# Gate products spread over the drain iterations of the attention loops, and the wait for copied logits moved inside the merge

A Trainium2 kernel in raw Bass, reviewed for correctness before it was run.

## The reference

~~~python
import jax, jax.numpy as jnp
from jax import lax
import numpy as np
D_MODEL = 1024
BATCH = 1
SEQ = 512
DEPTH = 2
GRID_W = 64
CTX_LEN = 256
EPS = 1e-6
ROPE_BASE = 10000.0
Q_BLOCK = 128
NEG_INF = -1e30
A_HEADS = 4
A_NOPE = 128
A_ROPE = 64
A_V = 128
A_Q_RANK = 256
A_KV_RANK = 128
B_HEADS = 8
B_KV_HEADS = 2
B_HD = 64
WINDOW = 128
C_HEADS = 4
C_DK = 64
C_DV = 128
C_DECAY_RANK = 16
C_DECAY_TEMP = 16.0
C_CHUNK = 64
D_HEADS = 4
D_KV_HEADS = 2
D_HD = 128
N_BRANCH = 4
BRANCH_W = 512
D_FF = 4 * D_MODEL
A_COLS = A_Q_RANK + A_KV_RANK + A_ROPE
B_COLS = (B_HEADS + 2 * B_KV_HEADS) * B_HD
C_COLS = 2 * C_HEADS * C_DK + 2 * C_HEADS * C_DV + 2 * C_DECAY_RANK
D_COLS = (D_HEADS + 2 * D_KV_HEADS) * D_HD
GATE_COLS = N_BRANCH * D_MODEL
IN_SPLITS = (A_COLS, B_COLS, C_COLS, D_COLS, GATE_COLS)
IN_COLS = A_COLS + B_COLS + C_COLS + D_COLS + GATE_COLS
kernel_name = 'hybrid_parallel_mixer_flow_block'
def rmsnorm(x, w):
    xf = x.astype(jnp.float32)
    y = xf * lax.rsqrt(jnp.mean(xf * xf, axis=-1, keepdims=True) + EPS)
    return (y * w.astype(jnp.float32)).astype(x.dtype)
def modulate(h, shift, scale):
    return h * (1 + scale) + shift
def split_cols(t, sizes):
    return jnp.split(t, [int(s) for s in np.cumsum(sizes)[:-1]], axis=-1)
def to_heads(t, n, d):
    b, l, _ = t.shape
    return t.reshape(b, l, n, d).transpose(0, 2, 1, 3)
def from_heads(t):
    b, h, l, d = t.shape
    return t.transpose(0, 2, 1, 3).reshape(b, l, h * d)
def rope_1d(x, pos):
    half = x.shape[-1] // 2
    inv = ROPE_BASE ** (-jnp.arange(half, dtype=jnp.float32) / half)
    ang = pos.astype(jnp.float32)[:, None] * inv[None, :]
    cos = jnp.cos(ang).astype(x.dtype)
    sin = jnp.sin(ang).astype(x.dtype)
    x1, x2 = x[..., :half], x[..., half:]
    return jnp.concatenate([x1 * cos - x2 * sin, x1 * sin + x2 * cos], axis=-1)
def rope_2d(x, rows, cols):
    half = x.shape[-1] // 2
    return jnp.concatenate([rope_1d(x[..., :half], rows), rope_1d(x[..., half:], cols)], axis=-1)
def dense_block_attention(q, k, v, scale):
    b, hk, g, l, dk = q.shape
    nb = l // Q_BLOCK
    qb = q.reshape(b, hk, g, nb, Q_BLOCK, dk).transpose(3, 0, 1, 2, 4, 5)
    def one_block(qi):
        s = jnp.einsum('bhgqd,bhkd->bhgqk', qi, k).astype(jnp.float32) * scale
        p = jax.nn.softmax(s, axis=-1).astype(v.dtype)
        return jnp.einsum('bhgqk,bhkd->bhgqd', p, v)
    o = lax.map(one_block, qb)
    return o.transpose(1, 2, 3, 0, 4, 5).reshape(b, hk, g, l, v.shape[-1])
def mla_mixer(p_lat, p_ctx, q_norm_w, w_uq, kv_norm_w, w_ukv, rows, cols, need_ctx):
    def project(p, rope):
        c_q, c_kv, k_rope = split_cols(p, [A_Q_RANK, A_KV_RANK, A_ROPE])
        q = to_heads(rmsnorm(c_q, q_norm_w) @ w_uq, A_HEADS, A_NOPE + A_ROPE)
        kv = to_heads(rmsnorm(c_kv, kv_norm_w) @ w_ukv, A_HEADS, A_NOPE + A_V)
        q_nope, q_rope = q[..., :A_NOPE], q[..., A_NOPE:]
        k_nope, v = kv[..., :A_NOPE], kv[..., A_NOPE:]
        k_rope = k_rope[:, None]
        if rope:
            q_rope = rope_2d(q_rope, rows, cols)
            k_rope = rope_2d(k_rope, rows, cols)
        k_rope = jnp.broadcast_to(k_rope, k_nope.shape[:-1] + (A_ROPE,))
        q = jnp.concatenate([q_nope, q_rope], axis=-1)[:, :, None]
        k = jnp.concatenate([k_nope, k_rope], axis=-1)
        return q, k, v
    scale = (A_NOPE + A_ROPE) ** -0.5
    q, k, v = project(p_lat, True)
    qc, kc, vc = project(p_ctx, False)
    y = dense_block_attention(q, jnp.concatenate([kc, k], axis=2), jnp.concatenate([vc, v], axis=2), scale)
    y_lat = from_heads(y[:, :, 0])
    y_ctx = from_heads(dense_block_attention(qc, kc, vc, scale)[:, :, 0]) if need_ctx else None
    return y_lat, y_ctx
def window_sink_mixer(p_lat, p_ctx, sink, rows, cols, need_ctx):
    g = B_HEADS // B_KV_HEADS
    scale = B_HD ** -0.5
    def project(p, rope):
        q, k, v = split_cols(p, [B_HEADS * B_HD, B_KV_HEADS * B_HD, B_KV_HEADS * B_HD])
        q, k, v = to_heads(q, B_HEADS, B_HD), to_heads(k, B_KV_HEADS, B_HD), to_heads(v, B_KV_HEADS, B_HD)
        if rope:
            q, k = rope_2d(q, rows, cols), rope_2d(k, rows, cols)
        b, _, l, _ = q.shape
        return q.reshape(b, B_KV_HEADS, g, l, B_HD), k, v
    q, k, v = project(p_lat, True)
    qc, kc, vc = project(p_ctx, False)
    sink_f = sink.astype(jnp.float32).reshape(B_KV_HEADS, g)
    n_ctx = kc.shape[2]
    b, hk, _, t, d = q.shape
    nb = t // Q_BLOCK
    qb = q.reshape(b, hk, g, nb, Q_BLOCK, d)
    def bands(z):
        zp = jnp.pad(z, ((0, 0), (0, 0), (Q_BLOCK, Q_BLOCK), (0, 0)))
        return jnp.concatenate(
            [zp[:, :, j * Q_BLOCK: j * Q_BLOCK + t].reshape(b, hk, nb, Q_BLOCK, d) for j in range(3)], axis=3)
    kb, vb = bands(k), bands(v)
    qpos = jnp.arange(nb)[:, None] * Q_BLOCK + jnp.arange(Q_BLOCK)[None, :]
    kpos = jnp.arange(nb)[:, None] * Q_BLOCK - Q_BLOCK + jnp.arange(3 * Q_BLOCK)[None, :]
    valid = ((kpos[:, None, :] >= 0) & (kpos[:, None, :] < t)
             & (jnp.abs(qpos[:, :, None] - kpos[:, None, :]) <= WINDOW))
    s_loc = jnp.where(valid, jnp.einsum('bhgnqd,bhnkd->bhgnqk', qb, kb).astype(jnp.float32) * scale, NEG_INF)
    s_ctx = jnp.einsum('bhgnqd,bhcd->bhgnqc', qb, kc).astype(jnp.float32) * scale
    s_sink = jnp.broadcast_to(sink_f[None, :, :, None, None, None], s_loc.shape[:-1] + (1,))
    pr = jax.nn.softmax(jnp.concatenate([s_ctx, s_loc, s_sink], axis=-1), axis=-1).astype(v.dtype)
    o = (jnp.einsum('bhgnqc,bhcd->bhgnqd', pr[..., :n_ctx], vc)
         + jnp.einsum('bhgnqk,bhnkd->bhgnqd', pr[..., n_ctx:n_ctx + 3 * Q_BLOCK], vb))
    y_lat = from_heads(o.reshape(b, hk * g, t, d))
    if need_ctx:
        s = jnp.einsum('bhgqd,bhcd->bhgqc', qc, kc).astype(jnp.float32) * scale
        s_sink_c = jnp.broadcast_to(sink_f[None, :, :, None, None], s.shape[:-1] + (1,))
        pc = jax.nn.softmax(jnp.concatenate([s, s_sink_c], axis=-1), axis=-1)[..., :-1].astype(vc.dtype)
        oc = jnp.einsum('bhgqc,bhcd->bhgqd', pc, vc)
        y_ctx = from_heads(oc.reshape(b, hk * g, n_ctx, d))
    else:
        y_ctx = None
    return y_lat, y_ctx
def gla_chunk_scan(q, k, v, log_a, s0, with_out):
    b, h, t, dk = q.shape
    dv = v.shape[-1]
    n = t // C_CHUNK
    def chunks(z):
        return z.astype(jnp.float32).reshape(b, h, n, C_CHUNK, z.shape[-1]).transpose(2, 0, 1, 3, 4)
    lower_tri = jnp.tril(jnp.ones((C_CHUNK, C_CHUNK), dtype=bool))[:, :, None]
    def body(state, inp):
        qi, ki, vi, lai = inp
        cum = jnp.cumsum(lai, axis=2)
        last = cum[:, :, -1:, :]
        new_state = (jnp.exp(last[:, :, 0, :])[..., None] * state
                     + jnp.einsum('bhsd,bhse->bhde', ki * jnp.exp(last - cum), vi))
        if not with_out:
            return new_state, None
        o_inter = jnp.einsum('bhtd,bhde->bhte', qi * jnp.exp(cum), state)
        diff = cum[:, :, :, None, :] - cum[:, :, None, :, :]
        decay = jnp.exp(jnp.where(lower_tri, diff, -jnp.inf))
        scores = jnp.einsum('bhtd,bhsd,bhtsd->bhts', qi, ki, decay)
        return new_state, o_inter + jnp.einsum('bhts,bhse->bhte', scores, vi)
    state, o = lax.scan(body, s0, (chunks(q), chunks(k), chunks(v), chunks(log_a)))
    if with_out:
        o = o.transpose(1, 2, 0, 3, 4).reshape(b, h, t, dv)
    return state, o
def gla_mixer(p_lat, p_ctx, w_decay, b_decay, norm_w, need_ctx):
    def project(p):
        q, k, v, r, lr_f, lr_b = split_cols(
            p, [C_HEADS * C_DK, C_HEADS * C_DK, C_HEADS * C_DV, C_HEADS * C_DV, C_DECAY_RANK, C_DECAY_RANK])
        la_f = to_heads(jax.nn.log_sigmoid((lr_f @ w_decay[0] + b_decay[0]).astype(jnp.float32)) / C_DECAY_TEMP,
                        C_HEADS, C_DK)
        la_b = to_heads(jax.nn.log_sigmoid((lr_b @ w_decay[1] + b_decay[1]).astype(jnp.float32)) / C_DECAY_TEMP,
                        C_HEADS, C_DK)
        return (to_heads(q, C_HEADS, C_DK) * C_DK ** -0.5, to_heads(k, C_HEADS, C_DK),
                to_heads(v, C_HEADS, C_DV), r, la_f, la_b)
    q, k, v, r, la_f, la_b = project(p_lat)
    qc, kc, vc, rc, lac_f, lac_b = project(p_ctx)
    def flip(z):
        return z[:, :, ::-1]
    s0 = jnp.zeros((q.shape[0], C_HEADS, C_DK, C_DV), jnp.float32)
    s_cf, o_cf = gla_chunk_scan(qc, kc, vc, lac_f, s0, need_ctx)
    s_cb, o_cb = gla_chunk_scan(flip(qc), flip(kc), flip(vc), flip(lac_b), s0, need_ctx)
    _, o_f = gla_chunk_scan(q, k, v, la_f, s_cf, True)
    _, o_b = gla_chunk_scan(flip(q), flip(k), flip(v), flip(la_b), s_cb, True)
    def readout(o, gate):
        return from_heads(rmsnorm(o.astype(gate.dtype), norm_w)) * jax.nn.silu(gate)
    y_lat = readout(o_f + flip(o_b), r)
    y_ctx = readout(o_cf + flip(o_cb), rc) if need_ctx else None
    return y_lat, y_ctx
def qknorm_gqa_mixer(p_lat, p_ctx, q_norm_w, k_norm_w, rows, cols, need_ctx):
    g = D_HEADS // D_KV_HEADS
    scale = D_HD ** -0.5
    def project(p, rope):
        q, k, v = split_cols(p, [D_HEADS * D_HD, D_KV_HEADS * D_HD, D_KV_HEADS * D_HD])
        q = rmsnorm(to_heads(q, D_HEADS, D_HD), q_norm_w)
        k = rmsnorm(to_heads(k, D_KV_HEADS, D_HD), k_norm_w)
        v = to_heads(v, D_KV_HEADS, D_HD)
        if rope:
            q, k = rope_2d(q, rows, cols), rope_2d(k, rows, cols)
        b, _, l, _ = q.shape
        return q.reshape(b, D_KV_HEADS, g, l, D_HD), k, v
    q, k, v = project(p_lat, True)
    qc, kc, vc = project(p_ctx, False)
    b, _, _, t, _ = q.shape
    y = dense_block_attention(q, jnp.concatenate([kc, k], axis=2), jnp.concatenate([vc, v], axis=2), scale)
    y_lat = from_heads(y.reshape(b, D_HEADS, t, D_HD))
    if need_ctx:
        yc = dense_block_attention(qc, kc, vc, scale)
        y_ctx = from_heads(yc.reshape(b, D_HEADS, kc.shape[2], D_HD))
    else:
        y_ctx = None
    return y_lat, y_ctx
def gated_merge(ys, gate_logits, w_branch, w_o):
    b, l, _ = gate_logits.shape
    gates = jax.nn.sigmoid(gate_logits).reshape(b, l, N_BRANCH, D_MODEL)
    z = jnp.einsum('blnw,nwd->blnd', jnp.stack(ys, axis=2), w_branch)
    return jnp.einsum('blnd,blnd->bld', gates, z) @ w_o
def sqrelu_mlp(h, w1, w2):
    return jnp.square(jax.nn.relu(h @ w1)) @ w2
def setup_inputs(seed: int = 0) -> dict:
    key = jax.random.key(seed)
    ks = jax.random.split(key, 24)
    f32 = jnp.float32
    L, D = DEPTH, D_MODEL
    def nrm(k, shape, scale):
        return jax.random.normal(k, shape, f32) * scale
    def gain(k, shape):
        return 1.0 + 0.05 * jax.random.normal(k, shape, f32)
    return {
        'x': nrm(ks[0], (BATCH, SEQ, D), 1.0),
        'c': nrm(ks[1], (BATCH, D), 1.0),
        'ctx': nrm(ks[2], (BATCH, CTX_LEN, D), 1.0),
        'c_ctx': nrm(ks[3], (D,), 1.0),
        'ada_w': nrm(ks[4], (L, D, 6 * D), 0.5 * D ** -0.5),
        'ada_b': nrm(ks[5], (L, 6 * D), 0.01),
        'norm1_w': gain(ks[6], (L, D)),
        'norm2_w': gain(ks[7], (L, D)),
        'w_in': nrm(ks[8], (L, D, IN_COLS), D ** -0.5),
        'mla_q_norm_w': gain(ks[9], (L, A_Q_RANK)),
        'mla_w_uq': nrm(ks[10], (L, A_Q_RANK, A_HEADS * (A_NOPE + A_ROPE)), A_Q_RANK ** -0.5),
        'mla_kv_norm_w': gain(ks[11], (L, A_KV_RANK)),
        'mla_w_ukv': nrm(ks[12], (L, A_KV_RANK, A_HEADS * (A_NOPE + A_V)), A_KV_RANK ** -0.5),
        'swa_sink': nrm(ks[13], (L, B_HEADS), 1.0),
        'gla_w_decay': nrm(ks[14], (L, 2, C_DECAY_RANK, C_HEADS * C_DK), C_DECAY_RANK ** -0.5),
        'gla_b_decay': nrm(ks[15], (L, 2, C_HEADS * C_DK), 0.01),
        'gla_norm_w': gain(ks[16], (L, C_DV)),
        'gqa_q_norm_w': gain(ks[17], (L, D_HD)),
        'gqa_k_norm_w': gain(ks[18], (L, D_HD)),
        'w_branch': nrm(ks[19], (L, N_BRANCH, BRANCH_W, D), BRANCH_W ** -0.5),
        'w_o': nrm(ks[20], (L, D, D), D ** -0.5),
        'mlp_w1': nrm(ks[21], (L, D, D_FF), D ** -0.5),
        'mlp_w2': nrm(ks[22], (L, D_FF, D), D_FF ** -0.5),
        'final_norm_w': gain(ks[23], (D,)),
    }
def reference(x, c, ctx, c_ctx, ada_w, ada_b, norm1_w, norm2_w, w_in,
              mla_q_norm_w, mla_w_uq, mla_kv_norm_w, mla_w_ukv, swa_sink,
              gla_w_decay, gla_b_decay, gla_norm_w, gqa_q_norm_w, gqa_k_norm_w,
              w_branch, w_o, mlp_w1, mlp_w2, final_norm_w):
    t = x.shape[1]
    ROWS = t // GRID_W
    rows = jnp.repeat(jnp.arange(ROWS), GRID_W)
    cols = jnp.tile(jnp.arange(GRID_W), ROWS)
    xc = ctx
    sc = jax.nn.silu(c)
    scc = jax.nn.silu(c_ctx)
    for l in range(DEPTH):
        need_ctx = l < DEPTH - 1
        mod = jnp.split((sc @ ada_w[l] + ada_b[l])[:, None, :], 6, axis=-1)
        mod_c = jnp.split(scc @ ada_w[l] + ada_b[l], 6, axis=-1)
        h = modulate(rmsnorm(x, norm1_w[l]), mod[0], mod[1])
        hc = modulate(rmsnorm(xc, norm1_w[l]), mod_c[0], mod_c[1])
        p = split_cols(h @ w_in[l], IN_SPLITS)
        pc = split_cols(hc @ w_in[l], IN_SPLITS)
        ya, yca = mla_mixer(p[0], pc[0], mla_q_norm_w[l], mla_w_uq[l], mla_kv_norm_w[l], mla_w_ukv[l],
                            rows, cols, need_ctx)
        yb, ycb = window_sink_mixer(p[1], pc[1], swa_sink[l], rows, cols, need_ctx)
        yg, ycg = gla_mixer(p[2], pc[2], gla_w_decay[l], gla_b_decay[l], gla_norm_w[l], need_ctx)
        yd, ycd = qknorm_gqa_mixer(p[3], pc[3], gqa_q_norm_w[l], gqa_k_norm_w[l], rows, cols, need_ctx)
        x = x + mod[2] * gated_merge([ya, yb, yg, yd], p[4], w_branch[l], w_o[l])
        x = x + mod[5] * sqrelu_mlp(modulate(rmsnorm(x, norm2_w[l]), mod[3], mod[4]), mlp_w1[l], mlp_w2[l])
        if need_ctx:
            xc = xc + mod_c[2] * gated_merge([yca, ycb, ycg, ycd], pc[4], w_branch[l], w_o[l])
            xc = xc + mod_c[5] * sqrelu_mlp(modulate(rmsnorm(xc, norm2_w[l]), mod_c[3], mod_c[4]),
                                            mlp_w1[l], mlp_w2[l])
    return rmsnorm(x, final_norm_w)
_drawn_inputs = setup_inputs
def setup_inputs(seed=0):
    import zlib
    import numpy as np
    out = dict(_drawn_inputs(seed))
    spreads = {}
    factors = {'norm1_w': 3.5,
     'mla_q_norm_w': 8.0,
     'mla_kv_norm_w': 8.0,
     'swa_sink': 64.0,
     'gla_b_decay': 8.0,
     'gla_norm_w': 7.152,
     'gqa_q_norm_w': 8.0,
     'gqa_k_norm_w': 8.0}
    for name, (base, spread) in spreads.items():
        noise = np.random.default_rng([zlib.crc32(name.encode()), seed]).standard_normal(out[name].shape)
        drawn = base * np.exp(spread * noise) if base else spread * noise
        out[name] = __import__('jax').numpy.asarray(drawn.astype(out[name].dtype))
    for name, factor in factors.items():
        out[name] = (out[name] * factor).astype(out[name].dtype)
    return out
~~~

## The kernel before

This version passed the check below.

Parts that the change does not touch are left out, as marked.

~~~python
import numpy as np
import concourse.bass as bass
from concourse import mybir
from contextlib import ExitStack, contextmanager
P = 128
D_MODEL, SEQ, CTX, DEPTH, GRID_W = 1024, 512, 256, 2, 64
T = SEQ + CTX
KT = D_MODEL // P
NB, LB = T // P, SEQ // P
EPS, ROPE_BASE, NEG_INF = 1e-6, 10000.0, -1e30
A_HEADS, A_NOPE, A_ROPE, A_V, A_Q_RANK, A_KV_RANK = 4, 128, 64, 128, 256, 128
B_HEADS, B_KV, B_HD, WINDOW = 8, 2, 64, 128
B_GROUP = B_HEADS // B_KV
C_HEADS, C_DK, C_DV, C_RANK, C_TEMP = 4, 64, 128, 16, 16.0
D_HEADS, D_KV, D_HD = 4, 2, 128
N_BRANCH, BRANCH_W, D_FF = 4, 512, 4096
BK = BRANCH_W // P
FF_GROUPS = D_FF // D_MODEL
LEVELS = (64, 32, 16, 8, 4, 2, 1)
A0 = 0
B0 = A0 + A_Q_RANK + A_KV_RANK + A_ROPE
C_Q = B0 + (B_HEADS + 2 * B_KV) * B_HD
C_K = C_Q + C_HEADS * C_DK
C_V = C_K + C_HEADS * C_DK
C_R = C_V + C_HEADS * C_DV
C_LR = C_R + C_HEADS * C_DV
D0 = C_LR + 2 * C_RANK
G0 = D0 + (D_HEADS + 2 * D_KV) * D_HD
BRANCHES = "CABD"
BRANCH_INDEX = {"A": 0, "B": 1, "C": 2, "D": 3}
ADA_TILES = 6 * D_MODEL // P
ADA_FIRST = 2 * KT
ADA_BOTH, ADA_PER_LOOP = 2 * KT, 12
ADA_LAST = ADA_TILES - ADA_BOTH - ADA_PER_LOOP * (D_FF // D_MODEL - 2)
N_GATE = N_BRANCH * KT
MOD_SHIFT1, MOD_SCALE1, MOD_GATE1, MOD_SHIFT2, MOD_SCALE2, MOD_GATE2 = (KT * n for n in range(6))
PROJ = {
# ... lines 38 to 42 left out
FIRST_PIECES = KT // 2
X_PIECES = 4
GATES_FIRST = 3
SMALL_PIECES = 4
N_PROJ = {b: len(PROJ[b]) for b in BRANCHES}
LEVEL_GATES, WHOLE_GATES = 12, (1, 2)
LATER_GATES = ({"C": LEVEL_GATES + 5 * WHOLE_GATES[0], "A": 3, "B": 8, "D": 4},
               {"C": LEVEL_GATES + 5 * WHOLE_GATES[1], "A": 2, "B": 5, "D": 3})
FIRST_GATE = [{b: sum(n_gates[a] for a in BRANCHES[:n]) for n, b in enumerate(BRANCHES)} for n_gates in LATER_GATES]
COL, N_COLS = {}, 0
# ... lines 53 to 106 left out
def build(nc, w_ada, w8, w_gate, w_merge, xT, cvec, cols_d, small_d, wdec_d, tabs_d, const_d, glamask_d, winmask_d, out):
    f32, f32r, i32 = mybir.dt.float32, mybir.dt.float32r, mybir.dt.int32
    ALU, ACT, AX = mybir.AluOpType, mybir.ActivationFunctionType, mybir.AxisListType
    ctx = ExitStack()
    with ctx:
        ROW, N_ROWS = T * 4, 53
        n_const = 2 * P + 2 + KT * 32 + (2 * SEQ + P) + len(LEVELS) * P + 2 * P + 2 * ADA_TILES + 8 * KT + 2 * N_COLS + 100
        arena_bytes = N_ROWS * ROW + 6 * KT * P * 4 + 2 * KT * P * 4 + T * 4 + 2 * P * 4 + n_const * 4
        ctx.enter_context(nc.sbuf_tensor("arena", [P, arena_bytes // 4], f32))
# ... lines 116 to 120 left out
        R_X, R_H, R_M, R_Y, R_S = 0, KT, 3 * KT, 4 * KT, 5 * KT
        X = rows("X", R_X, KT)
        Hh, Hl = rows("Hh", R_H, KT, f32r), rows("Hl", R_H + KT, KT, f32r)
        Mh, Ml = rows("Mh", R_H, KT, f32r), rows("Ml", R_H + KT, KT, f32r)
        M = rows("M", R_M, KT)
# ... lines 126 to 128 left out
        XS = rows("XS", R_X, KT)
        SS = rows("SS", R_S, N_ROWS - R_S)
        QY = rows("QY", R_Y + BK, BK)
        qq, kk = rows("qq", R_M, C_HEADS), rows("kk", R_M + C_HEADS, C_HEADS)
        misc = SS[:, 12, :]
        V = rows("V", R_X, 4)
# ... lines 135 to 138 left out
        VA = rows("VA", R_S, 4)
# ... lines 140 to 188 left out
        slot = [ctx.enter_context(nc.psum_tensor(f"slot{k}", [P, 1024], f32)) for k in range(4)]
# ... lines 190 to 194 left out
        g_kept = nc.dram_tensor("g_kept", [N_GATE, P, T], f32, kind="Internal").ap()
        cs_kept = nc.dram_tensor("cs_kept", [2, P, KT], f32, kind="Internal").ap()
        x_kept = nc.dram_tensor("x_kept", [P, KT, T], f32, kind="Internal").ap()
        def sig(name, **kw):
            return Signal(ctx.enter_context(nc.semaphore(name)), **kw)
# ... lines 200 to 251 left out
        COPIES = {b: sum({"r": 0, "v": 2}.get(kind, 1) for kind, _ in PROJ[b]) for b in BRANCHES}
        B_SPLITS = sum(kind != "v" for kind, _ in PROJ["B"])
        COPIES["A"] += A_HEADS + A_HEADS // 2 + A_HEADS + NB
        OTHER_SQUARES = N_PROJ["A"] + sum(kind != "v" for kind, _ in PROJ["D"])
        OTHER_COPIES = sum(COPIES[b] for b in BRANCHES[1:])
# ... lines 257 to 284 left out
        def unit_bank(u):
            return unit_at[u % 2]
        def later_steps(branch, layer, hooks):
            n = LEVEL_GATES if branch == "C" else LATER_GATES[layer][branch]
            steps = [[] for _ in range(hooks)]
            for j in range(n):
                first, end = j * hooks // n, (j + 1) * hooks // n
                cut = end if layer else min(end - 1, first + (2 * (end - first) + 2) // 3)
                for part, a, b in ((0, first, cut), (1, cut, end)):
                    for h in range(a, b):
                        steps[h].append((j, part, (h - a) * KT // (b - a), (h - a + 1) * KT // (b - a)))
            return steps
        def later_ends(branch, layer, hooks):
            return [[(j, part) for j, part, _, end in step if end == KT] for step in later_steps(branch, layer, hooks)]
        def level_gate(layer, h, j):
            return WHOLE_GATES[layer] * (h + 1) + j
        def last_part(layer):
            return 0 if layer else 1
        EARLY = next(n for n, (kind, j) in enumerate(PROJ["C"]) if kind == "v")
        EARLY_COPIES = sum(kind != "r" for kind, _ in PROJ["C"][:EARLY])
        def decay_slot(h):
            return slot[0 if h else 1]
        LAG = 3
        EXP_AND_LN = "natural_log_exp_and_others"
        SCALE = {"A": (A_NOPE + A_ROPE) ** -0.5, "B": B_HD ** -0.5, "D": D_HD ** -0.5}
        PB = {"A": [XS[:, k, :] for k in range(3)] + [SS[:, 9, :]], "B": [SS[:, 3 + k, :] for k in range(4)], "D": [SS[:, 3 + k, :] for k in range(4)]}
        PT = {"A": at("PT_A", [NB, SEQ], f32, (R_S + 4) * ROW), "B": at("PT_B", [NB, SEQ], f32, (R_S + 7) * ROW)}
        PT["D"] = PT["B"]
        QS = rows("QS", R_X, B_HEADS, f32r)
        KS = [rows(f"KS{k}", R_S + k, 1, f32r) for k in range(3)] + [rows("KS3", R_S + 12, 1, f32r)]
        K_HIGH, K_LOW = [KS[0][:, 0, :], KS[1][:, 0, :]], [KS[2][:, 0, :], KS[3][:, 0, :]]
        QT = [SS[:, 3 + k, :] for k in range(3)]
        KD = at("KD", [2, T], f32, (R_X + 4) * ROW)
        VT = {"C": [XS[:, 4, :], XS[:, 5, :]], "B": [SS[:, 6, :], SS[:, 6, :]], "D": [XS[:, 6, :], XS[:, 7, :]]}
        VB = at("VB", [NB, P], f32, (R_S + 11) * ROW)
# ... lines 320 to 326 left out
        QR, KN = XS[:, 3:5, :], [XS[:, 5, :], XS[:, 6, :], XS[:, 7, :], SS[:, 8, :]]
        KR = SS[:, 11, :]
        KR_HIGH, KR_LOW = rows("KR_high", R_S + 12, 1, f32r)[:, 0, :], rows("KR_low", R_S + 11, 1, f32r)[:, 0, :]
        ROTATED_A = [slot[3][:, bank * SEQ:(bank + 1) * SEQ] for bank in range(2)]
        SQ = {"A": [SS[:, 9, :], SS[:, 10, :]], "D": [SS[:, 0, :], SS[:, 1, :]]}
        RSTD = {"A": [XS[:, 3, :], XS[:, 4, :]], "D": [SS[:, 2, :], SS[:, 3, :]]}
        ROT = {"A": SS[:, 10, :], "B": SS[:, 7, :], "D": SS[:, 12, :]}
# ... lines 334 to 344 left out
        SIZES = [[], []]
# ... lines 346 to 349 left out
        N_JOBS = len(SIZES[0])
        FIRST_FF = N_JOBS - 2 * FF_GROUPS * KT
# ... lines 352 to 363 left out
        FIRST_D = sum(N_PROJ[b] + LATER_GATES[0][b] + KT for b in BRANCHES[:-1])
        ADA_JOBS = list(range(3, 13)) + list(range(FIRST_D, FIRST_D + KT)) + list(range(FIRST_FF - KT, FIRST_FF - 1))
        ADA_JOBS += list(range(FIRST_FF + 1, FIRST_FF + KT))
        assert len(ADA_JOBS) == N_GATE
        ADA_STEPS = {"first": [x for x in range(KT, 2 * KT) for _ in range({KT: 1, 12: 3}.get(x, 2))],
# ... lines 369 to 543 left out
        def _(pe):
# ... lines 545 to 616 left out
            def two_jobs(x_high, x_low, n, release, per_k, between={}, pieces=None):
# ... lines 618 to 624 left out
                if pieces is None:
                    steps = [(k, ((0, lo, hi),)) for k in range(KT) for lo, hi in chunks(n)]
                elif n == pieces[-1][2]:
                    steps = [(k, [(bank, *part) for bank, part in enumerate((a, b) for a, b, _ in halves(n)) if lo <= part[0] and part[1] <= hi])
                             for k, lo, hi, _ in pieces]
                else:
                    steps = [(k, ((0, lo, hi),)) for k, lo, hi, _ in pieces if hi <= n]
                for i, (k, parts) in enumerate(steps):
                    if k in between and k not in [step[0] for step in steps[:i]]:
                        between[k]()
                    if pieces is not None or k not in [step[0] for step in steps[:i]]:
                        pe.wait_ge(per_k.sem, w.next(per_k))
                    for p, w_high, w_low in pair:
                        for a, (wp, xp) in enumerate(((w_high, x_high), (w_high, x_low), (w_low, x_high))):
                            for bank, lo, hi in parts:
                                at = bank * SEQ if bank else lo
                                last = mm(slot[2 * p][:, at:at + hi - lo], wp[:, k, :], xp[:, k, lo:hi],
                                          start=k == 0 and a == 0, stop=k == KT - 1 and a == 2)
                        if i == len(steps) - 1:
                            last.then_inc(job_done.sem, 1)
            def ones_sum(where, src, n, release, first=True, last=True):
# ... lines 646 to 702 left out
            def whole_gates_second(layer, first, end):
                last = whole_gate_latents(1, first, end) if layer else whole_gate_context(first, end)
                if end == KT:
                    whole_gate_over(last)
                    parts_done[0] += 2
            def later_over():
                pe.wait_ge(logits_copied.sem, parts_done[0])
            def norm_sum(n):
# ... lines 711 to 779 left out
            def branch_c(layer, nq):
                nc_q = nq // P
                pe.wait_ge(copied.sem, w.next(copied, COPIES["C"] - EARLY_COPIES))
                chain_begins()
                steps = later_steps("C", layer, C_HEADS * (len(LEVELS) + 1))
                def output_products(h):
                    pe.wait_ge(state_ready.sem, w.next(state_ready))
# ... lines 787 to 799 left out
                for h in range(C_HEADS):
# ... lines 801 to 810 left out
                    for n in range(len(LEVELS) + 1):
# ... lines 812 to 816 left out
                        else:
                            buffer = level_buffer(max(n - 1, 0))
                            left, right = ks[buffer], qs[buffer]
                        more = steps[h * (len(LEVELS) + 1) + n]
                        if n < 2:
                            pe.wait_ge(logits_copied.sem, whole_parts - (1 if n == 0 else 0))
# ... lines 823 to 863 left out
                pe.wait_ge(normed.sem, w.next(normed))
                for h in range(A_HEADS):
                    where = 2 * (h % 2)
                    pe.wait_ge(*slots.next(f"c{where}", copied))
                    for lo, hi in chunks(T):
                        last = mm(slot[where][:, lo:hi], w_ukv[:, h, :], XS[:, 2, lo:hi])
                    last.then_inc(proj_done.sem, 1)
                for n in range(NB):
                    where = 2 * (n % 2)
                    pe.wait_ge(*slots.next(f"c{where}", copied))
                    mm(slot[where][:, 0:A_HEADS * A_V], XS[:, 2, n * P:(n + 1) * P],
                       w_ukv[:, A_HEADS:2 * A_HEADS, :]).then_inc(proj_done.sem, 1)
                pe.wait_ge(normed.sem, w.next(normed, 2))
                order = [("rope", j) for j in range(2)] + [(None, h) for h in range(A_HEADS)]
                for n, (kind, h) in enumerate(order):
                    where = 2 * (n % 2)
                    pe.wait_ge(*slots.next(f"c{where}", copied))
                    block_at = h if kind is None else A_HEADS + h
                    for k in range(2):
                        for lo, hi in chunks(nq):
                            last = mm(slot[where][:, lo:hi], w_uq[:, k, block_at * P:(block_at + 1) * P], XS[:, k, lo:hi],
                                      start=k == 0, stop=k == 1)
                    last.then_inc(proj_done.sem, 1)
                    if n in (2, 3):
                        pe.wait_ge(copied.sem, w.next(copied, N_PROJ["A"] + A_HEADS + NB + 1 if n == 2 else 1))
                        chain_rotate(3 - n, QR[:, n - 2, :])
                pe.wait_ge(copied.sem, w.next(copied, A_HEADS - 1))
                pe.wait_ge(a_low.sem, w.next(a_low, 2))
                pe.wait_ge(*slots.last(1))
            def last_query_copied():
                pe.wait_ge(copied.sem, w.next(copied))
                chain_over(("c2", ("rotated", 0), ("rotated", 1)))
            def transpose_values_b():
                pe.wait_ge(copied.sem, slots.declared[copied])
                transposes(("unit", 0), slot[2], VT["B"][0], NB, copied).then_inc(tr_done.sem, 1)
                slots.held["unit", 1] = slots.held["unit", 0]
            def attention(branch, layer):
                tiles = attention_tiles(branch, layer)
                values_in = units = 0
                if branch != "A":
                    chain_begins()
                steps = later_steps(branch, layer, len(tiles))
                for i in range(len(tiles) + LAG + 1):
                    if i < len(tiles):
                        tile = tiles[i]
                        out_s = slot[i % 2]
                        pe.wait_ge(*slots.next(f"c{i % 2}", exp_ready))
                        a, b = score_span(branch, tile)
                        n = tile["n"]
                        qs_ = slice(n * P, (n + 1) * P)
                        if branch == "B":
                            g, j = tile["g"], tile["j"]
                            q = QS[:, 2 * j + g, qs_]
                            near = tile["keys"][:tile["lat"]]
                            edges = [m for m in near if m != n]
                            if near:
                                keys = slice(near[0] * P, (near[-1] + 1) * P)
                                mm(out_s[:, a:SEQ], q, K_HIGH[g][:, keys], start=True, stop=False)
                                mm(out_s[:, a:SEQ], q, K_LOW[g][:, keys], start=False, stop=False)
                            for m in edges:
                                dst = out_s[:, a + (m - near[0]) * P:a + (m - near[0] + 1) * P]
                                mm(dst, ident_r[:, :], winmask_r[:, 0 if m < n else 1, :], start=False, stop=m == edges[-1])
                            mm(out_s[:, SEQ:T], q, K_HIGH[g][:, SEQ:T], start=True, stop=False)
                            last = mm(out_s[:, SEQ:T], q, K_LOW[g][:, SEQ:T], start=False, stop=True)
                        else:
                            h = tile["h"]
                            if branch == "A" and (h, n) == (2, 0):
                                pe.wait_ge(a_low.sem, w.next(a_low))
                            for lo, hi in ((0, SEQ), (SEQ, T)):
                                if hi <= a:
                                    continue
                                if branch == "A":
                                    mm(out_s[:, lo:hi], QY[:, h, qs_], KN[h][:, lo:hi], start=True, stop=False)
                                    mm(out_s[:, lo:hi], Yh[:, h, qs_], KR_HIGH[:, lo:hi], start=False, stop=False)
                                    last = mm(out_s[:, lo:hi], Yh[:, h, qs_], KR_LOW[:, lo:hi], start=False, stop=True)
                                else:
                                    last = mm(out_s[:, lo:hi], QY[:, h, qs_], KD[:, h // (D_HEADS // D_KV), lo:hi])
                        last.then_inc(scores_done.sem, 1)
                        if branch == "A" and i == 0:
                            last_query_copied()
                        if branch == "B" and i == 0:
                            transpose_values_b()
                    if i > LAG and tiles[i - LAG - 1]["last"]:
                        tile = tiles[i - LAG - 1]
                        pe.wait_ge(pt_ready.sem, w.next(pt_ready, values_in))
                        values_in = 0
                        if branch == "B" and i == LAG + B_GROUP:
                            pe.wait_ge(copied.sem, w.next(copied, 1))
                        pe.wait_ge(*slots.next("values", y_low))
                        for x, m in enumerate(tile["keys"]):
                            pt = PT[branch][:, x, 0:tile["width"]]
                            flags = dict(start=x == 0, stop=x == len(tile["keys"]) - 1)
                            if branch == "B":
                                g = tile["g"]
                                by_half = pt.rearrange("p (a o s) -> p o a s", o=2, s=P)
                                for odd in range(2):
                                    strip = slice(odd * B_HD, (odd + 1) * B_HD)
                                    last = mm(values_at[strip, 0:2 * P].rearrange("p (a s) -> p a s", s=P),
                                              VB[:, m, g * B_HD:(g + 1) * B_HD], by_half[:, odd, :, :], **flags)
                            elif branch == "A":
                                values = VA[:, :, :].rearrange("p a t -> p (a t)")[:, m * SEQ + tile["h"] * P:m * SEQ + (tile["h"] + 1) * P]
                                last = mm(values_at[:, 0:tile["width"]], values, pt, **flags)
                            else:
                                last = mm(values_at[:, 0:tile["width"]], V[:, tile["h"] // 2, m * P:(m + 1) * P], pt, **flags)
                        last.then_inc(o_done.sem, 1)
                    if LAG <= i < len(tiles) + LAG:
                        tile = tiles[i - LAG]
                        pe.wait_ge(prob_ready.sem, w.next(prob_ready))
                        probs = PB[branch][(i - LAG) % (LAG + 1)]
                        for lo, hi in key_units(tile):
                            pe.wait_ge(*slots.next(("unit", units % 2), pt_ready))
                            for x in range(lo, hi):
                                last = pe.transpose(unit_bank(units)[:, (x - lo) * P:(x - lo + 1) * P], probs[:, x * P:(x + 1) * P], ident[:, :])
                            last.then_inc(prob_t.sem, 1)
                            units += 1
                            values_in += 1
                    if i < len(tiles):
                        for step in steps[i]:
                            later_gate(layer, *step[1:])
                chain_over(("c0", "c1", ("unit", 0), ("unit", 1)))
            def merge(branch, layer, nq, groups):
                later_over()
                held = {"C": 1, "B": nq // P}.get(branch, 2 if nq == T else 1)
                pe.wait_ge(y_low.sem, w.next(y_low, groups - held))
                def last_outputs():
                    pe.wait_ge(y_low.sem, w.next(y_low, held))
                for x in range(KT):
                    p = jobs[0] % 2
                    pe.wait_ge(low_done.sem, w.next(low_done))
                    pe.wait_ge(*slots.next(2 * p, z_read))
                    split_product(slot[2 * p], *weights(), Yh, Yl, nq, BK, within=last_outputs if x == 0 else None,
                                  within_at=2 if branch == "B" else 3).then_inc(job_done.sem, 1)
                    jobs[0] += 1
            def mlp(nq):
                def hidden(x, loop):
                    if loop == "first" and x == 0:
                        two_jobs(Hh, Hl, nq, ff_read, h_ready, pieces=norm_pieces(nq, False))
                    elif loop != "first" or x > 1:
                        job(Hh, Hl, nq, ff_read, x=x if loop == "loop" else None)
                def back(x, loop):
                    if loop == "last" and x == KT - 1:
                        last_job(Uh, Ul, nq, ff_read, nq == T)
                        return
                    job(Uh, Ul, nq, ff_read, per_k=u_low if x == 0 else None, x=KT + x if loop == "loop" else None)
                def group(loop):
                    for x in range(KT):
                        hidden(x, loop)
                    for x in range(KT):
                        back(x, loop)
                group("first")
                p = jobs[0] % 2
                with w.loop(FF_GROUPS - 2, 2 * KT):
                    group("loop")
                jobs[0] += (FF_GROUPS - 3) * 2 * KT
                slots.after_loop(ff_read, (FF_GROUPS - 2) * 2 * KT, (2 * p, 2 * (1 - p)))
                group("last")
            pe.wait_ge(consts_in.sem, w.next(consts_in, 3))
            pe.wait_ge(init_done.sem, w.next(init_done))
            pe.wait_ge(cs_ready.sem, w.next(cs_ready))
            for layer in range(DEPTH):
                nq = queries(layer)
                if layer == 0:
                    first_modulation(0)
                    norm_sum(T)
                    first_columns(0)
                    for c in range(1, FIRST_PIECES - 1):
                        first_modulation(c)
                        first_columns(c)
                for b in BRANCHES:
                    if b in "BD":
                        pe.wait_ge(tab_in.sem, w.next(tab_in))
                    project(b, nq)
                    if b == "C":
                        branch_c(layer, nq)
                    if b == "A":
# ... lines 1039 to 1053 left out
        def _(act):
# ... lines 1055 to 1266 left out
            def branch_c(layer, nq):
                f, b = slice(0, C_DK), slice(C_DK, P)
                hooks = len(LEVELS) + 1
                ends = later_ends("C", layer, C_HEADS * hooks)
                def gates_out(h, n):
                    for j, part in ends[h * hooks + n]:
                        later_out(layer, part)
                        later_high(part == last_part(layer))
# ... lines 1275 to 1328 left out
                    if h + 1 < C_HEADS:
                        decays(layer, h + 1)
                    gates_out(h, hooks - 3)
                    gates_out(h, hooks - 2)
                    gates_out(h, hooks - 1)
                output_squares()
                rsqrt(slot[0], nq, C_DV, acc)
                act.wait_ge(lvl_done.sem, w.next(lvl_done, len(LEVELS)))
                levels_over()
                output_high(C_HEADS - 1)
                for i in range(WHOLE_GATES[layer]):
                    whole_latents_out(layer, i)
                    whole_over(layer, i + 1 < WHOLE_GATES[layer])
            def branch_a(layer, nq):
                for h in range(A_HEADS):
                    act.wait_ge(proj_done.sem, w.next(proj_done))
                    act.activation(KN[h], slot[2 * (h % 2)][:, 0:T], ACT.Copy).then_inc(copied.sem, 1)
                va = VA[:, :, :].rearrange("p a t -> p (a t)")
                for n in range(NB):
                    act.wait_ge(proj_done.sem, w.next(proj_done))
                    act.activation(va[:, n * SEQ:(n + 1) * SEQ], slot[2 * (n % 2)][:, 0:SEQ], ACT.Copy).then_inc(copied.sem, 1)
                act.wait_ge(normed.sem, w.next(normed, 3))
                for j in range(2):
                    act.wait_ge(proj_done.sem, w.next(proj_done))
                    act.activation(QR[:, j, 0:nq], slot[2 * j][:, 0:nq], ACT.Copy).then_inc(copied.sem, 1)
                for h in range(A_HEADS):
                    act.wait_ge(proj_done.sem, w.next(proj_done))
                    act.activation(QY[:, h, 0:nq], slot[2 * (h % 2)][:, 0:nq], ACT.Copy).then_inc(copied.sem, 1)
                    if h == 0:
                        act.wait_ge(roped.sem, w.next(roped, 2 + (6 if layer else 0)))
                        act.activation(KR_HIGH, KR, ACT.Copy).then_inc(a_high.sem, 1)
                    elif h < 3:
                        j = h - 1
                        act.wait_ge(roped.sem, w.next(roped))
                        for odd in range(2):
                            part = slice(odd * A_ROPE, (odd + 1) * A_ROPE)
                            ins = act.activation(Yh[part, 2 * j + odd, 0:nq], QR[part, j, 0:nq], ACT.Copy)
                        ins.then_inc(a_high.sem, 1)
            def attention(branch, layer):
                tiles = attention_tiles(branch, layer)
                units = [0]
                ends = later_ends(branch, layer, len(tiles)) + [[]] * (LAG + 2)
                def probabilities_out(of):
                    if not 0 <= of < len(tiles):
                        return
                    tile = tiles[of]
                    for lo, hi in key_units(tile):
                        act.wait_ge(prob_t.sem, w.next(prob_t))
                        act.activation(PT[branch][:, lo:hi, tile["col"]:tile["col"] + P],
                                       unit_bank(units[0])[:, 0:(hi - lo) * P].rearrange("p (b s) -> p b s", s=P), ACT.Copy).then_inc(pt_ready.sem, 1)
                        units[0] += 1
                later_begins()
                for i in range(len(tiles) + LAG + 2):
                    if i - 1 > LAG and tiles[i - LAG - 2]["last"]:
                        act.wait_ge(o_done.sem, w.next(o_done))
                        for hi_, ps in output_parts(branch, tiles[i - LAG - 2], Yh):
                            ins = act.activation(hi_, ps, ACT.Copy)
                        ins.then_inc(y_high.sem, 1)
                    over = ends[i - 1] if i > 0 else []
                    for j, part in over:
                        later_out(layer, part)
                    values_ahead = i > LAG and i - LAG - 1 < len(tiles) and tiles[i - LAG - 1]["last"]
                    if not values_ahead:
                        probabilities_out(i - LAG)
                    if i < len(tiles):
                        tile = tiles[i]
                        a, b = score_span(branch, tile)
                        s = i % 4
                        act.wait_ge(max_ready.sem, w.next(max_ready))
                        if branch == "B":
                            head = tile["g"] * B_GROUP + tile["j"]
                            act.activation(sink_e[:, s:s + 1], col(layer, "sink", head), ACT.Exp, bias=negmax[:, s:s + 1])
                        act.activation(PB[branch][i % (LAG + 1)][:, 0:b - a], slot[i % 2][:, a:b], ACT.Exp, bias=negmax[:, s:s + 1],
                                       scale=SCALE[branch], accum_out=sums[:, s:s + 1]).then_inc(exp_ready.sem, 1)
                    if values_ahead:
                        probabilities_out(i - LAG)
                    if branch == "B" and i == 0:
                        act.wait_ge(tr_done.sem, w.next(tr_done))
                        act.activation(VB[:, :, :].rearrange("p a t -> p (a t)"), slot[2][:, 0:T], ACT.Copy).then_inc(copied.sem, 1)
                    for j, part in over:
                        later_high(part == last_part(layer) and j + 1 < LATER_GATES[layer][branch])
            def merge(branch, nq):
                act.preload_act_table(ACT.Sigmoid)
# ... lines 1412 to 1523 left out
        def _(dve):
# ... lines 1525 to 1758 left out
            def branch_c(layer, nq):
# ... lines 1760 to 1762 left out
                hooks = len(LEVELS) + 1
                ends = later_ends("C", layer, C_HEADS * hooks)
                later_begins()
                def gates_out(h, n):
                    for j, part in ends[h * hooks + n]:
                        later_out(layer, part)
                def gates_low(h, n):
                    if n < 0:
                        h, n = h - 1, n + hooks
                    if h >= 0:
                        for j, part in ends[h * hooks + n]:
                            later_low(part == last_part(layer))
                def whole_out(more=True):
# ... lines 1776 to 1867 left out
                    if h + 1 < C_HEADS:
                        decay_sums(layer, h + 1)
                    gates_out(h, hooks - 1)
                    overlay(len(LEVELS))
                    gates_low(h, hooks - 2)
                    dve.wait_ge(lvl_read.sem, w.next(lvl_read))
                gates_low(C_HEADS, -1)
                dve.wait_ge(oc_done.sem, w.next(oc_done))
                gated_output(C_HEADS - 1)
                normed_output(C_HEADS - 1)
                output_low(C_HEADS - 1)
                for i in range(WHOLE_GATES[layer]):
                    whole_out(i + 1 < WHOLE_GATES[layer])
            def branch_a(layer, nq):
                dve.wait_ge(rstd_ready.sem, w.next(rstd_ready))
                dve.scalar_tensor_tensor(out=XS[:, 2, :], in0=XS[:, 2, :], scalar=col(layer, "a_kv"), in1=RSTD["A"][1],
                                         op0=ALU.mult, op1=ALU.mult).then_inc(normed.sem, 1)
                dve.wait_ge(rstd_ready.sem, w.next(rstd_ready))
                for k in range(2):
                    dve.scalar_tensor_tensor(out=XS[:, k, 0:nq], in0=XS[:, k, 0:nq], scalar=col(layer, "a_q", k), in1=RSTD["A"][0][:, 0:nq],
                                             op0=ALU.mult, op1=ALU.mult).then_inc(normed.sem, 1)
                rope(KR, ROTATED_A[0], ROT["A"], A_ROPE, src=misc)
                dve.wait_ge(roped.sem, w.next(roped))
                done(dve.tensor_copy(KR[0:A_ROPE, SEQ:T], misc[0:A_ROPE, SEQ:T]))
                dve.tensor_copy(KR[A_ROPE:P, :], KR[0:A_ROPE, :]).then_inc(roped.sem, 1)
                dve.wait_ge(roped.sem, w.next(roped))
                for j in range(2):
                    rope(QR[:, j, :], ROTATED_A[1 - j], ROT["A"])
                    dve.wait_ge(roped.sem, w.next(roped))
                    if j == 0:
                        dve.wait_ge(a_high.sem, w.next(a_high))
                        dve.tensor_tensor(KR_LOW, KR, KR_HIGH.bitcast(f32), ALU.subtract).then_inc(a_low.sem, 1)
                for j in range(2):
                    dve.wait_ge(a_high.sem, w.next(a_high))
                    for odd in range(2):
                        part, other = slice(odd * A_ROPE, (odd + 1) * A_ROPE), slice((1 - odd) * A_ROPE, (2 - odd) * A_ROPE)
                        high = Yh[part, 2 * j + odd, 0:nq].bitcast(f32)
                        ins = dve.tensor_tensor(Yh[other, 2 * j + odd, 0:nq], QR[part, j, 0:nq], high, ALU.subtract)
                    ins.then_inc(a_low.sem, 1)
            def attention(branch, layer):
                tiles = attention_tiles(branch, layer)
                ends = later_ends(branch, layer, len(tiles)) + [[]] * (LAG + 2)
                later_begins()
                for i in range(len(tiles) + LAG + 2):
                    over = ends[i - 1] if i > 0 else []
                    for j, part in over:
                        later_out(layer, part)
                    if i - 1 > LAG and tiles[i - LAG - 2]["last"]:
                        dve.wait_ge(y_high.sem, w.next(y_high))
                        for (lo_, ps), (hi_, _) in zip(output_parts(branch, tiles[i - LAG - 2], Yl), output_parts(branch, tiles[i - LAG - 2], Yh)):
                            ins = dve.tensor_tensor(lo_, ps, hi_.bitcast(f32), ALU.subtract)
                        ins.then_inc(y_low.sem, 1)
                    if i < len(tiles):
                        tile = tiles[i]
                        a, b = score_span(branch, tile)
                        s = i % 4
                        dve.wait_ge(scores_done.sem, w.next(scores_done))
                        done(dve.reduce_max(rowmax[:, s:s + 1], slot[i % 2][:, a:b], axis=AX.X))
                        if branch == "B":
                            head = tile["g"] * B_GROUP + tile["j"]
                            ins = dve.tensor_scalar(negmax[:, s:s + 1], rowmax[:, s:s + 1], -SCALE[branch], nsink[:, head:head + 1], ALU.mult, ALU.min)
                        else:
                            ins = dve.tensor_scalar(negmax[:, s:s + 1], rowmax[:, s:s + 1], -SCALE[branch], None, ALU.mult)
                        ins.then_inc(max_ready.sem, 1)
                    if 1 <= i <= len(tiles):
                        tile = tiles[i - 1]
                        a, b = score_span(branch, tile)
                        s = (i - 1) % 4
                        dve.wait_ge(exp_ready.sem, w.next(exp_ready))
                        if branch == "B":
                            done(dve.tensor_tensor(sums[:, s:s + 1], sums[:, s:s + 1], sink_e[:, s:s + 1], ALU.add))
                        done(dve.reciprocal(recip[:, s:s + 1], sums[:, s:s + 1]))
                        pb = PB[branch][(i - 1) % (LAG + 1)][:, 0:b - a]
                        dve.tensor_scalar(pb, pb, recip[:, s:s + 1], None, ALU.mult).then_inc(prob_ready.sem, 1)
                    for j, part in over:
                        later_low(part == last_part(layer) and j + 1 < LATER_GATES[layer][branch])
            def first_layer_product(layer, n):
                if layer or n not in ADA_JOBS:
                    return
                t = ADA_JOBS.index(n)
                if n in (ADA_JOBS[0], FIRST_D, FIRST_FF - KT):
                    dve.wait_ge(cs_back.sem, w.next(cs_back))
                full = ada_g_full[t % 2]
# ... lines 1951 to 2145 left out
def kernel(x, c, ctx, c_ctx, ada_w, ada_b, norm1_w, norm2_w, w_in, mla_q_norm_w, mla_w_uq, mla_kv_norm_w, mla_w_ukv,
# ... lines 2147 to 2199 left out
    arrays = {
# ... lines 2201 to 2205 left out
        "tabs": np.stack([rope_table(A_ROPE), rope_table(D_HD)]), "ident": np.concatenate([np.eye(P, dtype=np.float32), np.tile(np.eye(32, 2, dtype=np.float32), (P // 32, 1))], axis=1),
# ... lines 2207 to 2209 left out
    aps = [nc.dram_tensor(f"{n}_dram", a.shape, mybir.dt.from_np(a.dtype), kind="ExternalInput").ap() for n, a in arrays.items()]
    out = nc.dram_tensor("out_dram", (P, KT, SEQ), mybir.dt.float32, kind="ExternalOutput").ap()
# ... lines 2212 to 2216 left out
~~~

## The change

The deferred gate-logit products fill TensorE idle time during attention. They used to be spread over the iterations that issue scores only; this version also uses the LAG drain iterations, so the work is thinner per iteration and the pipeline's tail is filled. ScalarE and VectorE take their evacuation schedule from the same longer hook count. The wait for the last copied logits moves behind the first merge product, so that product need not stall on the last gate.

~~~diff
--- before.py
+++ after.py
@@ -901,9 +901,9 @@
                 tiles = attention_tiles(branch, layer)
                 values_in = units = 0
                 if branch != "A":
                     chain_begins()
-                steps = later_steps(branch, layer, len(tiles))
+                steps = later_steps(branch, layer, len(tiles) + LAG)
                 for i in range(len(tiles) + LAG + 1):
                     if i < len(tiles):
                         tile = tiles[i]
                         out_s = slot[i % 2]
@@ -976,14 +976,13 @@
                                 last = pe.transpose(unit_bank(units)[:, (x - lo) * P:(x - lo + 1) * P], probs[:, x * P:(x + 1) * P], ident[:, :])
                             last.then_inc(prob_t.sem, 1)
                             units += 1
                             values_in += 1
-                    if i < len(tiles):
+                    if i < len(tiles) + LAG:
                         for step in steps[i]:
                             later_gate(layer, *step[1:])
                 chain_over(("c0", "c1", ("unit", 0), ("unit", 1)))
             def merge(branch, layer, nq, groups):
-                later_over()
                 held = {"C": 1, "B": nq // P}.get(branch, 2 if nq == T else 1)
                 pe.wait_ge(y_low.sem, w.next(y_low, groups - held))
                 def last_outputs():
                     pe.wait_ge(y_low.sem, w.next(y_low, held))
@@ -993,8 +992,10 @@
                     pe.wait_ge(*slots.next(2 * p, z_read))
                     split_product(slot[2 * p], *weights(), Yh, Yl, nq, BK, within=last_outputs if x == 0 else None,
                                   within_at=2 if branch == "B" else 3).then_inc(job_done.sem, 1)
                     jobs[0] += 1
+                    if x == 0:
+                        later_over()
             def mlp(nq):
                 def hidden(x, loop):
                     if loop == "first" and x == 0:
                         two_jobs(Hh, Hl, nq, ff_read, h_ready, pieces=norm_pieces(nq, False))
@@ -1366,9 +1367,9 @@
                         ins.then_inc(a_high.sem, 1)
             def attention(branch, layer):
                 tiles = attention_tiles(branch, layer)
                 units = [0]
-                ends = later_ends(branch, layer, len(tiles)) + [[]] * (LAG + 2)
+                ends = later_ends(branch, layer, len(tiles) + LAG) + [[]] * 2
                 def probabilities_out(of):
                     if not 0 <= of < len(tiles):
                         return
                     tile = tiles[of]
@@ -1905,9 +1906,9 @@
                         ins = dve.tensor_tensor(Yh[other, 2 * j + odd, 0:nq], QR[part, j, 0:nq], high, ALU.subtract)
                     ins.then_inc(a_low.sem, 1)
             def attention(branch, layer):
                 tiles = attention_tiles(branch, layer)
-                ends = later_ends(branch, layer, len(tiles)) + [[]] * (LAG + 2)
+                ends = later_ends(branch, layer, len(tiles) + LAG) + [[]] * 2
                 later_begins()
                 for i in range(len(tiles) + LAG + 2):
                     over = ends[i - 1] if i > 0 else []
                     for j, part in over:
~~~

## The check

The check is the build for the chip, then a run in the instruction-level simulator with its race detector on. The run must end, and the outputs must be finite and agree with the reference within bounds. The ways it can end:

A. it passes
B. a data race: two accesses to the same memory (SBUF, PSUM or DRAM) that nothing orders, a PSUM bank conflict among them
C. a semaphore race: a wait that different increments can meet, or an increment or clear that is not ordered with a wait and can change what the wait sees
D. deadlock or hang: instructions wait on each other for ever, whether the build finds the cycle, the simulator stops, or the run times out
E. NaN or inf turns up in an output or on the way
F. wrong values: finite, but they differ from the reference by more than the check allows
G. a read of memory that was never written or still holds another tile's data, or an access out of bounds
H. the build refuses the kernel: no space, an operand or instruction that the hardware rules do not allow, or a check of the builder such as low-precision accumulation
I. the chip stops the program with an error

## The review, before the run

**Loop bounds: safe.** PE runs `range(len(tiles) + LAG + 1)` and indexes `steps[i]` only below `len(tiles) + LAG`, which is the new list length. On ACT and DVE, `ends` has len+LAG+2 entries and the largest index read is len+LAG. A gate ending at hook len+LAG-1 is evacuated at i = len+LAG, inside both loops. All three engines changed their hook count together.

**Cycles in the drain: safe.** A gate ending in PE iteration h is waited for by `later_out` early in iteration h+1 on ACT and DVE. Before that, ACT needs `o_done` and `prob_t`, both issued by PE no later than iteration h. The next weights come from `later_high`/`later_low` at the end of h+1. PE has issued its scores, values and transposes of h+1 before it reaches the gate step. With i >= len(tiles) there are only fewer waits.

**Moved `later_over()`: probably safe.**
- In A, B and D, merge job 0 writes `slot[2 * p]`, that is slot 0 or 2, guarded by `slots.next(2 * p, z_read)` after `chain_over`. Values and later gates appear to sit in slot 3.
- In those branches `last_outputs` waits for the final `y_low`. DVE and ACT produce it after their last `later_out`, so the wait adds no new cycle.
- C is weaker. Its last whole gates are copied out after `output_high(C_HEADS - 1)`, so `last_outputs` does not cover them. If a whole gate occupies the slot of merge job 0 and no other wait orders its copy before that job, that is a PSUM race. The placement is not shown.

**Weights and operands: safe.** Job order (projection, gates, merge) is unchanged. D's merge may write `Mh`/`Ml` over `Hh`/`Hl`, but only behind merge jobs that follow the last gate in PE order.

**Step division: least trusted.** `later_steps` gives each hook `(h - a) * KT // (b - a)` to `(h - a + 1) * KT // (b - a)`, with KT = 8. A span longer than 8 hooks produces empty ranges.

Spans before the change:
- Layer 0, A: 24 hooks for 3 gates, split 6 and 2.
- Layer 1, A: 16 hooks for 2 gates, exactly 8 each.
- Layer 1, B: 32 hooks for 5 gates, 6 or 7 each. Layer 1, D: 16 for 3, 5 or 6 each.
- No span exceeded 8, so no range was empty.

Spans after the change:
- Layer 0, A: 9 per gate, split 6 and 3. B: 51 for 8 gates. D: 27 for 4. All fit.
- Layer 1, B: 35 for 5, 7 each. D: 19 for 3, 6 or 7. Both fit.
- Layer 1, A: 19 for 2 gates, spans 9 and 10, with `cut = end`, so one part takes the whole span.
  - Span 9 gives (0,0), (0,1), (1,2), and so on.
  - Span 10 gives (0,0), (0,1), …, (3,4), (4,4), (4,5), and so on.

Each of these two gates therefore has two calls of `later_gate` with first = 0. The body of `later_gate` is not shown. Its sibling tests `if end == KT` for the end, so a test of `first == 0` for the beginning is likely. The begin work should include a wait like merge's `pe.wait_ge(low_done.sem, w.next(low_done))`, and `w.next` advances the expected count on every call.

Under that reading, the (0,0) call consumes gate 0's `low_done` and the (0,1) call waits for gate 1's. Gate 1's weights are split only after gate 0 is over, through `later_low(part == last_part(layer) and j + 1 < ...)`. PE, ACT and DVE then wait on each other in layer 1, branch A.

If the begin work is keyed on `k == 0` inside the k loop, or empty ranges return early, the change is harmless. `ends` is unaffected, because only the last hook of a span has end == KT.

**Numerics: safe.** K order and the products themselves are unchanged.

Chances: A 30, B 7, C 2, D 54, E 1, F 3, G 1, H 2, I 0.

Forecast: D

## The result

The version deadlocked.

~~~text
DeadlockException: Deadlock detected!
simulate(): machine quiescent with 29 timeline(s) still parked — deadlock:
  core 0 I-12542: parked on SemWait { wait: SyncWait { sync_type: semaphore, id: 124, ant_name: Some("low_done"), wait_mode: sem_ge_imm, wait_value: Some(216), wait_reg: None }, receive_overhead_ns: 12 }
  core 0 I-1498: parked on SemWait { wait: SyncWait { sync_type: semaphore, id: 182, ant_name: Some("y_low"), wait_mode: sem_ge_imm, wait_value: Some(40), wait_reg: None }, receive_overhead_ns: 8 }
  core 0 I-19222: parked on DeviceAcquire { device: Engine { engine: Activation, component: WAIT_STAGE }, role: OTHER, parts: DeviceParts { mask: 65535, mode: 0 } }
  core 0 I-19222: parked on SemWait { wait: SyncWait { sync_type: semaphore, id: 175, ant_name: Some("max_ready"), wait_mode: sem_ge_imm, wait_value: Some(108), wait_reg: None }, receive_overhead_ns: 8 }
  core 0 I-19224: parked on DeviceAcquire { device: Engine { engine: Activation, component: WAIT_STAGE }, role: OTHER, parts: DeviceParts { mask: 65535, mode: 0 } }
  core 0 I-19226: parked on DeviceAcquire { device: Engine { engine: Activation, component: WAIT_STAGE }, role: OTHER, parts: DeviceParts { mask: 65535, mode: 0 } }
  core 0 I-19228: parked on DeviceAcquire { device: Engine { engine: Activation, component: WAIT_STAGE }, role: OTHER, parts: DeviceParts { mask: 65535, mode: 0 } }
  core 0 I-19230: parked on DeviceAcquire { device: Engine { engine: Activation, component: WAIT_STAGE }, role: OTHER, parts: DeviceParts { mask: 65535, mode: 0 } }
  core 0 I-19232: parked on DeviceAcquire { device: Engine { engine: Activation, component: WAIT_STAGE }, role: OTHER, parts: DeviceParts { mask: 65535, mode: 0 } }
  core 0 I-19234: parked on DeviceAcquire { device: Engine { engine: Activation, component: WAIT_STAGE }, role: OTHER, parts: DeviceParts { mask: 65535, mode: 0 } }
  core 0 I-19236: parked on DeviceAcquire { device: Engine { engine: Activation, component: WAIT_STAGE }, role: OTHER, parts: DeviceParts { mask: 65535, mode: 0 } }
  core 0 I-19240: parked on DeviceAcquire { device: Engine { engine: Activation, component: ISSUE_QUEUE }, role: OTHER, parts: DeviceParts { mask: 65535, mode: 0 } }
  core 0 I-24005: parked on SemWait { wait: SyncWait { sync_type: semaphore, id: 174, ant_name: Some("scores_done"), wait_mode: sem_ge_imm, wait_value: Some(108), wait_reg: None }, receive_overhead_ns: 7 }
  core 0 I-24007: parked on DeviceAcquire { device: Engine { engine: DVE, component: WAIT_STAGE }, role: OTHER, parts: DeviceParts { mask: 65535, mode: 0 } }
[cut]
~~~

## The repair

A later version passed the same check. Against the failing version:

~~~diff
--- before.py
+++ after.py
@@ -286,19 +286,21 @@
             return unit_at[u % 2]
         def later_steps(branch, layer, hooks):
             n = LEVEL_GATES if branch == "C" else LATER_GATES[layer][branch]
             steps = [[] for _ in range(hooks)]
             for j in range(n):
                 first, end = j * hooks // n, (j + 1) * hooks // n
                 cut = end if layer else min(end - 1, first + (2 * (end - first) + 2) // 3)
                 for part, a, b in ((0, first, cut), (1, cut, end)):
                     for h in range(a, b):
-                        steps[h].append((j, part, (h - a) * KT // (b - a), (h - a + 1) * KT // (b - a)))
+                        first_k, end_k = (h - a) * KT // (b - a), (h - a + 1) * KT // (b - a)
+                        if first_k < end_k:
+                            steps[h].append((j, part, first_k, end_k))
             return steps
         def later_ends(branch, layer, hooks):
             return [[(j, part) for j, part, _, end in step if end == KT] for step in later_steps(branch, layer, hooks)]
         def level_gate(layer, h, j):
             return WHOLE_GATES[layer] * (h + 1) + j
         def last_part(layer):
             return 0 if layer else 1
         EARLY = next(n for n, (kind, j) in enumerate(PROJ["C"]) if kind == "v")
         EARLY_COPIES = sum(kind != "r" for kind, _ in PROJ["C"][:EARLY])
~~~

## Why

The cause is the range arithmetic in `later_steps`, which the new hook count pushes out of the region where it worked.

Each hook gets `(h - a) * KT // (b - a)` to `(h - a + 1) * KT // (b - a)`, with KT = 8. Up to 8 hooks per span, no range is empty. Beyond 8, some are.

Before the change, layer 1 of branch A had 16 hooks for 2 gates, so 8 hooks each. With `len(tiles) + LAG` it has 19. Because `cut = end if layer`, gate 0 takes hooks 0 to 8 whole and gate 1 takes hooks 9 to 18 whole.
- Span 9 begins (0,0), (0,1).
- Span 10 begins (0,0), (0,1), and has one more empty range, (4,4), at hook 14.

No other branch or layer gets a part longer than 8 hooks.

`for step in steps[i]: later_gate(layer, *step[1:])` calls `later_gate` for the empty ranges too. Each gate thus gets two calls that begin at k = 0. The body of `later_gate` is left out. What follows fits a begin step that takes the next `low_done` value on every such call.

The trip follows from the message. Layer 0 has 24 + 48 + 24 = 96 attention tiles, heads times query blocks, and each increments `scores_done` once. The awaited value 108 is then the twelfth tile of layer 1, branch A, which is trip 11.

So TensorE issued the scores of trip 10 (value 107) and stopped before those of trip 11. The only place there that fits a `low_done` wait is the gate step at the end of trip 10. Hook 10 is the (0,1) call of gate 1, directly after its (0,0) call at hook 9.

In code order:
- TensorE, trip 10: scores 107, then the gate step, parked on `low_done` 216. Scores 108 come after it, in trip 11.
- VectorE, trip 11: `dve.wait_ge(scores_done.sem, w.next(scores_done))`, parked at 108. No gate ended at hook 9 or 10, so no `later_low` that could raise `low_done` falls due before this wait. The next one comes later in VectorE's code.
- ScalarE: parked on `max_ready` 108, which VectorE raises after that wait.

TensorE needs an increment that VectorE makes only later, and VectorE needs scores that TensorE issues only later. ScalarE is blocked behind VectorE, and the other Activation entries queue behind its wait.

On this reading the two gates take four `low_done` values instead of two. The first three were met, so weight splitting must run at least one job ahead.

The repair adds `if first_k < end_k:` before the append. Only ranges without work are dropped, so each part of a gate begins once and the k values covered are unchanged. An empty range never has end == KT, so `later_ends`, and with it the ScalarE and VectorE schedules, is the same as before. TensorE's surplus calls vanish, which is a cure. Computing `first_k` and `end_k` into names is only form.

The longer loop guard, the padded `ends` and the moved `later_over()` all remain in the passing version, so none of them is a fault by itself.

Left open: the exact bodies of `later_gate` and `later_low`, how 216 is composed, and which engine holds the `y_low` wait for 40. VectorE raises `y_low` in this loop, so that wait can be a consequence. The tile count of 96 rests on heads times blocks, since `attention_tiles` is left out, and the trip number assumes that no line left out raises `scores_done`.

## On a chip

It would hang on a chip as well: the wait count is in the program, and the increment it needs lies behind an instruction that waits for the waiter. The Trainium skill's page "Debugging Trainium Hangs" names an unsatisfiable set of semaphore waits as a cause of kernel hangs; no run on a chip is shown.

## The review in hindsight

The forecast was right. What decided it was dividing the new hook counts by the gate counts for every attention branch in both layers. That isolated layer 1, branch A, with "spans 9 and 10", wrote out the empty (0,0) range, and noted that `w.next` advances the count on each call. The repair removes just the empty ranges.

One detail does not fit the run. The review said that the "(0,1) call waits for gate 1's" weights and that these "are split only after gate 0 is over". That would stop TensorE in trip 1, with VectorE waiting for `scores_done` 99. The message shows 108, so TensorE stopped in trip 10, which is gate 1's second call. The distance at which splits run ahead is in lines left out above.

The suspicion about `later_over()` and branch C did not come true: the passing version keeps the move with the race detector on.

## What to carry to other kernels

When a change alters the number of hooks over which fixed work is spread, recompute every `i * K // n` range for every case and look for n larger than K, where some ranges come out empty. Check what the callee does when it is given an empty range. A callee that begins a job when the range starts at 0 can begin twice and take one semaphore count too many. Drop empty ranges where the schedule is built, and check that job begins match the producer's increments.
